# A change to a kernel

A Trainium2 kernel in raw Bass. Each change is traced through the code before it is run; then its result is given, and at the end why.

## The inputs

From the reference program:

~~~python
D_MODEL = 1024
BATCH = 1
SEQ = 256
DEPTH = 1
CHUNK = 64
CONV_A_GROUPS = 8
CONV_A_GROUP_DIM = D_MODEL // 16
CONV_A_DIM = CONV_A_GROUPS * CONV_A_GROUP_DIM
CONV_A_WIDTH = 3
DN_HEADS = 4
DN_HEAD_DIM = D_MODEL // 8
DN_DIM = DN_HEADS * DN_HEAD_DIM
DN_CONV_WIDTH = 4
MIX_DIM = CONV_A_DIM + DN_DIM
IN_PROJ_DIM = 3 * CONV_A_DIM + 4 * DN_DIM + 2 * DN_HEADS
N_GROUPS = 4
EXPERTS_PER_GROUP = 8
N_EXPERTS = N_GROUPS * EXPERTS_PER_GROUP
TOP_K = 2
EXPERT_FF = D_MODEL // 2
MOE_BLOCK = 128
EPS = 1e-6
DEPTH_2 = 2
N_EVEN = (DEPTH_2 + 1) // 2
N_ODD = DEPTH_2 // 2
RET_HEADS = 4
RET_DV = D_MODEL // 2 // RET_HEADS
RET_DK = RET_DV
ROPE_BASE = 10000.0
GLA_HEADS = 4
GLA_DV = D_MODEL // 2 // GLA_HEADS
GLA_DK = GLA_DV // 2
GLA_RANK = 16
GLA_TAU = 16.0
AB_IN = sum(AB_SIZES)
HGRN_DK = 128
HGRN_HEADS = D_MODEL // HGRN_DK
HGRN_DV = D_MODEL // HGRN_HEADS
C_IN = 4 * D_MODEL
D_FF = ((8 * D_MODEL // 3 + 255) // 256) * 256
N_EXPERTS_2 = 8
_drawn_inputs = setup_inputs
def setup_inputs(seed=0):
    out = dict(first_inputs(seed))
    for name, value in second_inputs(seed + 1).items():
        if name != "x":
            out[name + "_2"] = value
    return out
def setup_inputs(seed=0):
    import zlib
    import numpy as np
    out = dict(_drawn_inputs(seed))
    spreads = {}
    factors = {'norm_mix_g_2': 2.91,
     'norm_ffn_g_2': 9.13,
     'final_norm_g_2': 8.076,
     'gla_b_a2_2': 4.074,
     'ret_norm_g_2': 22.853,
     'gla_norm_g_2': 8.0,
     'hgrn_lb_logits_2': 8.0,
     'hgrn_norm_g_2': 30.417}
    for name, (base, spread) in spreads.items():
        noise = np.random.default_rng([zlib.crc32(name.encode()), seed]).standard_normal(out[name].shape)
        drawn = base * np.exp(spread * noise) if base else spread * noise
        out[name] = __import__('jax').numpy.asarray(drawn.astype(out[name].dtype))
    for name, factor in factors.items():
        out[name] = (out[name] * factor).astype(out[name].dtype)
    return out
~~~

## The kernel

This version passes the check below. Parts that the changes do not touch are left out, as marked.

~~~python
from contextlib import ExitStack
import concourse.bass as bass
from concourse import mybir
import numpy as np
F32 = mybir.dt.float32
F32R = mybir.dt.float32r
I32 = mybir.dt.int32
ALU = mybir.AluOpType
ACT = mybir.ActivationFunctionType
AX_X = mybir.AxisListType.X
EXP_LN = "natural_log_exp_and_others"
P = 128
T = 256
NT = T // P
D = 1024
KC = D // P
CH = 64
NCH = T // CH
H4 = 4
HC = H4 * T
PIECE = 4096
SLOTS = 7
DENSE_SLOTS = 5
TOKENS, HIS = 5, 6
LEVELS = (32, 16, 8, 4, 2, 1)
EPS = 1e-6
BIG = 1e30
C_EYE, C_GROUP, C_CAUSAL, C_BEFORE, C_IOTA, C_ROT = (n * P for n in range(6))
# ... lines 29 to 32 left out
C_HALF = C_RETK + H4
# ... lines 34 to 36 left out
CONSTS = C_SMALL_END
# ... lines 38 to 75 left out
    def step(self):
        self.n += 1
        return self.sem, 1
    def name(self, what):
        assert (self.label, what) not in self.found, (self.label, what)
        self.found[self.label, what] = self.n
    def at(self, what):
        return self.sem, self.known[self.label, what] if self.known else 1
    def last(self, back=0):
        return self.sem, self.n - back
def program(nc, known, A, upto=99):
    found = {}
    ctx = ExitStack()
    with ctx:
# ... lines 90 to 95 left out
        def two_views(name, shape, cuts):
            with ExitStack() as parts:
                rounded = [parts.enter_context(nc.sbuf_tensor(f"{name}_r{n}", [P, size], F32R))
# ... lines 99 to 102 left out
        hT = sb("hT", [P, KC, T])
        consts = sb("consts", [P, CONSTS])
# ... lines 105 to 115 left out
        before = consts[:, C_BEFORE:C_BEFORE + P]
        def level_mask(n):
            return consts[:, C_LEVEL + n * P:C_LEVEL + (n + 1) * P]
        def param(name, n=1, at=0):
            return small[:, SMALL[name] + at:SMALL[name] + at + n]
# ... lines 121 to 123 left out
        def carve_r(at, n):
            part = 0
            while at >= ARENA_CUTS[part]:
                at -= ARENA_CUTS[part]
                part += 1
            assert at + n <= ARENA_CUTS[part]
            return arena_r[part][:, at:at + n]
        def bank(b, n=1):
            return psum[:, b:b + n, :].rearrange("p b c -> p (b c)")
        def per_head(ap):
            return ap.rearrange("p (h t) -> p h t", h=H4)
        def inst(ap, h, t):
            return ap[:, h * T + t * P:h * T + t * P + P]
        def spread(mask, n=8):
            return mask.unsqueeze(1).to_broadcast([P, n, P])
# ... lines 139 to 143 left out
        landed = {part: [sem(f"{part}_landed_{s}") for s in range(SLOTS)]
                  for part in ("one", "moe1", "two", "moe2")}
        loaded_positions = sem("loaded_positions")
        out_written = sem("out_written")
        stages = ("mix1", "route1", "mix2", "ffn", "hgrn", "route2", "final")
# ... lines 149 to 153 left out
        for m in ("moe1", "moe2"):
            moe_sems[m] = {w: sem(f"{m}_{w}") for w in (
# ... lines 156 to 160 left out
        def cols(w, c0, n=512):
            return w[:, c0:c0 + n].rearrange("(k p) n -> p k n", p=P), KC, n
        def rows(w, r0, k):
            return w[r0:r0 + k * P, :].rearrange("(k p) n -> p k n", p=P), k, D
        w_in, w_out = A["w_in"][0], A["w_out"][0]
        ab_in, ab_out = A["ab_w_in_2"][0], A["ab_w_out_2"][0]
        c_in, c_out = A["c_w_in_2"][0], A["c_w_out_2"][0]
        ffn_g, ffn_u, ffn_d = A["ffn_w_gate_2"][0], A["ffn_w_up_2"][0], A["ffn_w_down_2"][0]
        FF = ffn_g.shape[1]
        FFC = FF // 256
# ... lines 171 to 178 stand in the diff
            if c:
                TWO.append((f"ffn_d{c - 1}", rows(ffn_d, (c - 1) * 256, 2)))
        TWO.append((f"ffn_d{FFC - 1}", rows(ffn_d, (FFC - 1) * 256, 2)))
        for half in range(2):
            for what, at in (("f", 1024), ("q", 0), ("i", 2048), ("g", 3072)):
                TWO.append((f"h{what}{half}", cols(c_in, at + half * 512)))
        TWO += [("out3_0", cols(c_out, 0)), ("out3_1", cols(c_out, 512))]
        order = {"one": [n for n, _ in ONE], "two": [n for n, _ in TWO]}
        def piece(part, name):
            n = order[part].index(name)
            before_ = [order[part][m] for m in range(n % DENSE_SLOTS, n + 1, DENSE_SLOTS)]
            return (ring[:, n % DENSE_SLOTS, :], landed[part][n % DENSE_SLOTS],
                    sum(32 if x.startswith("ffn_gu") else 16 for x in before_))
        def slot_of(part, name):
            return order[part].index(name) % DENSE_SLOTS
        def piece_used(name):
            stage = ("mix1" if name in order["one"] else "ffn" if name.startswith("ffn") else
                     "hgrn" if name[0] == "h" or name.startswith("out3") else "mix2")
# ... lines 197 to 211 left out
        tail_at = HC * 10
        a_pos = carve(tail_at + HC * 8, T).bitcast(I32)
        block = ctx.enter_context(nc.Block())
        @block.sync
        def _(sp):
# ... lines 217 to 222 left out
            def send_part(part, pieces, wait_before=None):
                for n, (name, view) in enumerate(pieces):
                    if part == "one" and n == 1:
                        sp.dma_start(consts[:, :], A["consts"]).then_inc(loaded_consts, 16)
# ... lines 227 to 231 left out
                    if name.startswith("ffn_gu"):
                        for half, (src, k, w) in enumerate(view):
                            sp.dma_start(ring[:, slot, :].rearrange("p (k a n) -> p k a n", a=2, n=256)[:, :, half, :],
                                         src).then_inc(landed[part][slot], 16)
# ... lines 236 to 298 left out
            for m in range(NP2):
                slot = m % SLOTS
                if m < SLOTS:
                    last = max(n for n in range(n_two) if n % DENSE_SLOTS == slot) if slot < DENSE_SLOTS else None
                    sp.wait_ge(*piece_used("hg1" if last is None else TWO[last][0]))
# ... lines 304 to 318 left out
            sp.dma_start(A["out"], hT[:, :, :]).then_inc(out_written, 16)
# ... lines 320 to 322 left out
        def norm_scalar(act, st, tag, waits):
# ... lines 324 to 332 left out
            nc.scalar.activation(RSTD, bank(7)[:, 0:T], ACT.Ln, bias=eps_col, scale=1.0 / D).then_inc(*s.step())
            act.wait_ge(*s.last())
            nc.scalar.activation(RSTD, RSTD, ACT.Exp, scale=-0.5).then_inc(*s.step())
            s.name(f"{tag}_rstd")
        def norm_tensor(pe, st, tag, waits=()):
# ... lines 338 to 346 left out
        def norm_vector(v, st, tag, gain, out, name, waits=()):
            v.wait_ge(*S[st].at(f"{tag}_rstd"))
            for w in waits:
                v.wait_ge(*w)
            for k in range(KC):
                nc.vector.scalar_tensor_tensor(out[:, k, :], xT[:, k, :], gain[:, k:k + 1], RSTD,
                                               ALU.mult, ALU.mult).then_inc(*V[st].step())
                if k == 3:
                    V[st].name(f"{name}_first")
            V[st].name(name)
# ... lines 357 to 365 left out
        def tokens_hi(act, st, tag="h"):
            for half in range(2):
                act.wait_ge(*V[st].at(tag if half else f"{tag}_first"))
                ks = slice(4 * half, 4 * half + 4)
                nc.scalar.activation(tok[0][:, ks, :], hT[:, ks, :], ACT.Copy).then_inc(*S[st].step())
                S[st].name(f"tok_hi{half}")
        def round_next(act, st, part, names, name, half):
            after = names[names.index(name) + 1]
            if not after.startswith("out"):
                weights_hi_of(act, st, part, after, (2 * half, 2 * half + 1), before=name)
        def tokens_lo(dve, st):
            for half in range(2):
                dve.wait_ge(*S[st].at(f"tok_hi{half}"))
                ks = slice(4 * half, 4 * half + 4)
                nc.vector.tensor_tensor(tok[1][:, ks, :], hT[:, ks, :], tok[0][:, ks, :].bitcast(F32), ALU.subtract)\
                    .then_inc(*V[st].step())
            V[st].name("tok_lo")
        def weights_hi_of(act, st, part, name, quarters, before=None):
            n = order[part].index(name)
            _, landed_sem, value = piece(part, name)
# ... lines 386 to 393 left out
        def weights_lo_of(pool, st, part, name, quarters=range(4)):
            n = order[part].index(name)
            w = ring[:, n % DENSE_SLOTS, :].rearrange("p (k n) -> p k n", n=512)
            lo = ring_r[n % DENSE_SLOTS][:, :].rearrange("p (k n) -> p k n", n=512)
            for q in quarters:
                pool.wait_ge(*S[st].at(f"{name}_hi{q}"))
                c = slice(q * P, (q + 1) * P)
                nc.gpsimd.tensor_tensor(lo[:, :, c], w[:, :, c], w_hi[:, :, c].bitcast(F32), ALU.subtract)\
                    .then_inc(*G[st].step())
                G[st].name(f"{name}_lo{q}")
        def project(pe, st, part, name, free, quarters=range(4)):
            lo = ring_r[slot_of(part, name)][:, :].rearrange("p (k n) -> p k n", n=512)
            b0 = 2 * (proj_count[0] % 2)
# ... lines 407 to 423 left out
        def project_rows(pe, st, part, name, free, quarters=range(4)):
            lo = ring_r[slot_of(part, name)][:, :].rearrange("p (k n) -> p k n", n=512)
            b0 = 2 * (proj_count[0] % 2)
# ... lines 427 to 445 left out
        class ProjectionFill:
            def __init__(self, proj, name):
                self.proj, self.name, self.done = proj, name, 0
            def fill(self, n):
                for _ in range(n):
                    if self.done < 4:
                        self.proj(self.name, (self.done,))
                        self.done += 1
        class OutProjection:
            def __init__(self, pe, st, part, tag, src, early, waits):
                self.pe, self.st, self.part, self.tag, self.early, self.done = pe, st, part, tag, early, 0
                self.src = src.rearrange("p (k t) -> p k t", t=T)
                self.waits = waits
            def block(self, b, chunks, first):
                wt, _, _ = piece(self.part, f"{self.tag}_{b // 4}")
                w = wt.rearrange("p (k n) -> p k n", n=512)
                for k in chunks:
                    mm = nc.tensor.matmul(bank(b // 2)[:, (b % 2) * T:(b % 2 + 1) * T],
                                          w[:, k, (b % 4) * P:(b % 4 + 1) * P], self.src[:, k, :],
                                          start=(first and k == chunks[0] and b % 2 == 0),
                                          stop=(not first and k == chunks[-1]), skip_group_check=True)
                return mm
            def fill(self, n):
                for _ in range(n):
                    if self.done == 8:
                        return
                    if self.done == 0:
                        for w in self.waits:
                            self.pe.wait_ge(*w)
                    if self.done % 4 == 0:
                        _, landed_sem, value = piece(self.part, f"{self.tag}_{self.done // 4}")
                        self.pe.wait_ge(landed_sem, value)
                    self.block(self.done, self.early, True)
                    self.done += 1
            def finish(self, ready):
                self.fill(8)
                self.pe.wait_ge(*ready)
                late = [k for k in range(KC) if k not in self.early]
                for b in range(8):
                    mm = self.block(b, late, False)
                    if b % 2:
                        mm.then_inc(*E[self.st].step())
# ... lines 488 to 494 stand in the diff
            return (lambda half: []) if n < 2 else (lambda half: marks(names[n - 2], half))
        m1_convin = carve(0, 12 * 260).rearrange("p (b t) -> p b t", t=260)
        m1_conv = carve(3120, 3 * HC)
        m1_ycat = carve(3120 + 3 * HC, KC * T)
        m1_sz = carve(3120 + 3 * HC + 2048, HC)
        base = 3120 + 3 * HC + 3072
        m1_ahx = carve(base, 4 * 260).rearrange("p (b t) -> p b t", t=260)
        m1_ab = carve(base + 1040, HC)
        m1_ac = carve(base + 2064, HC)
        base += 3088
        m1_mt = [carve(base, HC), carve(base + HC, HC)]
        m1_sq = m1_mt
        base += 2 * HC
        m1_AT = carve(base, HC)
        m1_vb, m1_kbg, m1_kd = (carve(base + HC * (1 + n), HC) for n in range(3))
        base += 4 * HC
# ... lines 511 to 514 left out
        m1_expG, m1_kb, m1_DT = (carve(HC * n, HC) for n in range(3))
        m1_LT = m1_kb
        m1_X, m1_Y, m1_U = (carve(3120 + 3 * HC + 3072 + HC * n, HC) for n in range(3))
        m1_kd2 = m1_expG
        m1_u, m1_wT = m1_mt
        m1_q, m1_k, m1_v = (m1_conv[:, n * HC:(n + 1) * HC] for n in range(3))
        gcol = {n: m1_g[:, 8 * i:8 * i + 8] for i, n in enumerate(
            ("beta", "g", "gc", "gl", "t0", "t1", "t2", "t3", "egc", "kdec0", "kdec1", "bg"))}
        def ht(ap):
            return ap.rearrange("p (h t) -> p h t", t=NT)
        def mixer1_tensor(pe):
# ... lines 526 to 531 left out
            tail = param("tail1", 64).rearrange("p (k n) -> p k n", n=8)
            for t in range(NT):
                for k in range(KC):
                    mm = nc.tensor.matmul(bank(6)[:, t * 8:t * 8 + 8], hT[:, k, t * P:(t + 1) * P], tail[:, k, :],
# ... lines 536 to 538 left out
            def proj(name, quarters=range(4)):
                project(pe, st, "one", name, free_by(st, PROJ1, name, lambda n, half: [s.at(f"{n}_{half}")]),
                        quarters)
# ... lines 542 to 567 left out
            bv = ht(gcol["beta"])
# ... lines 569 to 617 left out
            for n in range(1, len(LEVELS)):
# ... lines 619 to 633 left out
                for half in range(2):
                    pe.wait_ge(*s.at(f"U{n}_{half}"))
# ... lines 636 to 696 left out
        def mixer1_scalar(act):
# ... lines 698 to 707 left out
            nc.scalar.activation(gcol["t0"], gcol["beta"], ACT.Exp, scale=-1.0).then_inc(*s.step())
# ... lines 709 to 711 left out
            nc.scalar.activation(m1_g[:, 96:100], param("a_log", 4), ACT.Exp).then_inc(*s.step())
            s.name("gates")
            def keep(name, out, func=ACT.Copy, rounded=0):
                b0 = 2 * (PROJ1.index(name) % 2)
                for half in range(2):
                    if half >= rounded:
                        round_next(act, st, "one", PROJ1, name, half)
                    act.wait_ge(*e.at(f"{name}_{half}"))
                    nc.scalar.activation(out(half), bank(b0 + half).rearrange("p (b t) -> p b t", t=T),
                                         func).then_inc(*s.step())
                    s.name(f"{name}_{half}")
            def two(ap, half):
# ... lines 724 to 732 left out
            for n, w in enumerate("qkv"):
                nc.scalar.activation(m1_conv[:, n * HC:(n + 1) * HC], m1_conv[:, n * HC:(n + 1) * HC],
                                     ACT.Silu).then_inc(*s.step())
# ... lines 736 to 738 left out
            for n, w in enumerate("qk"):
                act.wait_ge(*s.at(f"silu_{w}"))
                nc.scalar.activation(m1_sq[n], m1_conv[:, n * HC:(n + 1) * HC], ACT.Square).then_inc(*s.step())
# ... lines 742 to 749 left out
            for n, (w, out) in enumerate((("q", m1_AT), ("k", m1_vb))):
# ... lines 751 to 753 left out
                nc.scalar.activation(out, out, ACT.Exp, scale=-0.5).then_inc(*s.step())
# ... lines 755 to 757 left out
            nc.scalar.activation(m1_sq[0], m1_ycat[:, 0:HC], ACT.Square).then_inc(*s.step())
            s.name("ya_sq")
            act.wait_ge(*e.at("ya_sum"))
            nc.scalar.activation(m1_ac, bank(2, 2), ACT.Ln, bias=eps_col, scale=1.0 / CH).then_inc(*s.step())
            s.name("ya_ln")
            act.wait_ge(*s.last())
            nc.scalar.activation(m1_ac, m1_ac, ACT.Exp, scale=-0.5).then_inc(*s.step())
# ... lines 765 to 770 left out
            for n in range(1, len(LEVELS)):
                for half in range(2):
                    act.wait_ge(*e.at(f"U{n}_{half}"))
                    if n > 1:
                        act.wait_ge(*e.at(f"Z{n - 1}_{half}"))
# ... lines 776 to 785 left out
            nc.scalar.activation(m1_X, bank(4, 2), ACT.Ln, bias=eps_col, scale=1.0 / P).then_inc(*s.step())
            act.wait_ge(*s.last())
            nc.scalar.activation(m1_X, m1_X, ACT.Exp, scale=-0.5).then_inc(*s.step())
# ... lines 789 to 805 left out
        def mixer1_vector(dve):
# ... lines 807 to 830 left out
            nc.vector.tensor_scalar(gcol["t0"], gcol["t0"], 1e37, 1.0, ALU.min, ALU.add).then_inc(*v.step())
# ... lines 832 to 839 left out
            for n, w in enumerate("qkv"):
                for half in range(2):
                    dve.wait_ge(*s.at(f"{w}_{half}"))
                for tap in range(4):
                    for b in range(4):
# ... lines 845 to 850 left out
                        else:
                            dve.wait_ge(*v.last(3))
                            nc.vector.scalar_tensor_tensor(out, m1_convin[:, blk, tap:tap + T], wt, out,
                                                           ALU.mult, ALU.add).then_inc(*v.step())
# ... lines 855 to 870 left out
            nc.vector.tensor_tensor(gcol["bg"], gcol["beta"], gcol["egc"], ALU.mult).then_inc(*v.step())
# ... lines 872 to 894 left out
            for tap in range(3):
                for b in range(4):
# ... lines 897 to 899 left out
                    else:
                        dve.wait_ge(*v.last(3))
                        nc.vector.scalar_tensor_tensor(y[:, b, :], m1_ahx[:, b, tap:tap + T], w, y[:, b, :],
                                                       ALU.mult, ALU.add).then_inc(*v.step())
            dve.wait_ge(*v.last())
            dve.wait_ge(*s.at("a_b_1"))
            nc.vector.tensor_tensor(m1_ycat[:, 0:HC], m1_ycat[:, 0:HC], m1_ab, ALU.mult).then_inc(*v.step())
# ... lines 907 to 942 left out
            for n in range(1, len(LEVELS)):
                last = n == len(LEVELS) - 1
                for half in range(2):
                    dve.wait_ge(*e.at(f"Z{n}_{half}"))
# ... lines 947 to 956 left out
            for c in range(NCH):
# ... lines 958 to 964 left out
                if c < NCH - 1:
# ... lines 966 to 968 left out
                    for h in range(H4):
# ... lines 970 to 972 left out
                        else:
                            nc.vector.scalar_tensor_tensor(m1_S[c % 2][:, hs], m1_S[(c - 1) % 2][:, hs],
                                                           m1_g[:, 100 + 4 * h + c:101 + 4 * h + c], bank(5)[:, hs],
                                                           ALU.mult, ALU.add).then_inc(*v.step())
# ... lines 977 to 980 left out
            nc.vector.scalar_tensor_tensor(yb, bank(6, 2), param("dn_g"), m1_X, ALU.mult, ALU.mult).then_inc(*v.step())
# ... lines 982 to 985 left out
        def add_residual(dve, st, tag):
            for b in range(4):
                dve.wait_ge(*E[st].at(f"{tag}_{b // 2}_{b % 2}"))
# ... lines 989 to 1003 left out
        HALF = PIECE // 2
# ... lines 1005 to 1076 left out
            def do(ins):
                ins.then_inc(*v.step())
                dve.wait_ge(*v.last())
# ... lines 1080 to 1260 left out
        def moe_scalar(act, m):
            sem_, U, per, C = m.sem, m.units, m.per, m.slots
            v = V[m.st]
            def silu(i, u):
                act.wait_ge(sem_["gate_done"], i * U + u + 1 + 1)
                act.wait_ge(sem_["hidden_done"], i * U + u + 1)
                nc.scalar.activation(x_silu, bank(m.banks(u)[0]), ACT.Silu).then_inc(sem_["silu_done"], 1)
# ... lines 1268 to 1365 left out
        def moe2_tensor(pe):
# ... lines 1367 to 1378 left out
            def gate_or_up(i, what, u):
                m_ = MOE2_ORDER.index((what, u))
                out = bank(m.banks(u)["gu".index(what)])
                for half in range(2):
# ... lines 1383 to 1385 left out
                    lo = ring_r[m_ % SLOTS][:, half * HALF:(half + 1) * HALF].rearrange("p (k n) -> p k n", n=512)
# ... lines 1387 to 1414 left out
            def down(i, u):
# ... lines 1416 to 1419 left out
                for half in range(2):
# ... lines 1421 to 1423 left out
                    lo = ring_r[m_ % SLOTS][:, half * HALF:(half + 1) * HALF].rearrange("p (f n) -> p f n", n=D)
# ... lines 1425 to 1475 left out
        def moe2_scalar(act):
# ... lines 1477 to 1492 left out
            def silu(i, u):
                act.wait_ge(sem_["gate_done"], i * U + u + 1 + 1)
                act.wait_ge(sem_["hidden_done"], i * U + u + 1)
                nc.scalar.activation(x_silu, bank(m.banks(u)[0]), ACT.Silu).then_inc(sem_["silu_done"], 1)
# ... lines 1497 to 1598 left out
        c_qt, c_kt, c_AT = (carve(HC * n, HC) for n in (2, 3, 4))
        c_kd = [carve(HC * 5, HC), carve(HC * 6, HC)]
        c_S = [carve(HC * 7, 512), carve(HC * 7 + 512, 512)]
        y_cat = carve(HC * 8, KC * T)
        c_small = carve(HC * 20, 128)
        c_decay = c_small[:, 0:16]
        c_retk = c_small[:, 16:24]
        c_lb, c_omlb = c_small[:, 24:32], c_small[:, 32:40]
        NL = len(LEVELS)
# ... lines 1608 to 1624 left out
        def gated_tensor_round(pe, x, n):
            v, tag = V[x.st], x.tag
            b0 = 4 + 2 * (n % 2)
            if n == 0:
                pe.wait_ge(*v.at(tag + "ready"))
                scores(pe, x, "r0", x.k, c_qt if x.padded else x.q, b0)
            else:
                pe.wait_ge(*v.at(f"{tag}q{n}"))
                pe.wait_ge(*G[x.st].at(f"{tag}k{n}"))
                if n >= 2:
                    pe.wait_ge(*v.at(f"{tag}taken{n - 2}"))
                scores(pe, x, f"r{n}", x.kt, c_qt, b0)
        def gated_scalar_round(act, x, n):
            s, v = S[x.st], V[x.st]
            w = x.w[n % 2]
            act.wait_ge(*v.at(f"{x.tag}d{n}"))
            nc.scalar.activation(w, w, ACT.Abs).then_inc(*s.step())
            act.wait_ge(*s.last())
            nc.scalar.activation(w, w, ACT.Exp, scale=-1.0).then_inc(*s.step())
            s.name(f"{x.tag}w{n}")
        def gated_pool_round(pool, x, n):
            pool.wait_ge(*S[x.st].at(f"{x.tag}w{n}"))
            if n >= 2:
                pool.wait_ge(*E[x.st].at(f"{x.tag}r{n - 1}"))
            nc.gpsimd.tensor_tensor(x.kt, x.k, x.w[n % 2], ALU.mult).then_inc(*G[x.st].step())
            G[x.st].name(f"{x.tag}k{n}")
# ... lines 1651 to 1660 left out
        def scaled_queries(dve, x, w, scale=1.0):
# ... lines 1662 to 1684 left out
        def take_scores(dve, x, n):
            e, v = E[x.st], V[x.st]
            b0 = 4 + 2 * (n % 2)
            dve.wait_ge(*e.at(f"{x.tag}r{n}"))
            if n == 0:
                nc.vector.tensor_tensor(blocks(c_AT), blocks(bank(b0, 2)), spread(eye), ALU.mult).then_inc(*v.step())
            else:
                mask = level_mask(n - 1).bitcast(I32).unsqueeze(1).to_broadcast([P, 8, P])
                nc.vector.copy_predicated(blocks(c_AT), mask, blocks(bank(b0, 2))).then_inc(*v.step())
            v.name(f"{x.tag}taken{n}")
            dve.wait_ge(*v.last())
        def gated_vector_end(dve, x):
# ... lines 1697 to 1699 left out
            dve.wait_ge(*G[x.st].at(f"{tag}k{NL}"))
# ... lines 1701 to 1708 left out
            nc.vector.tensor_copy(c_decay[:, 0:4 * x.nb], x.w[1][:, CH - 1::CH]).then_inc(*v.step())
            dve.wait_ge(*v.last())
        def gated_scalar_end(act, x):
            s, v = S[x.st], V[x.st]
            tag = x.tag
            act.wait_ge(*v.at(tag + "last"))
            nc.scalar.activation(x.w[1], x.g, ACT.Exp).then_inc(*s.step())
            s.name(tag + "eg")
            nc.scalar.activation(x.w[0], x.w[0], ACT.Abs).then_inc(*s.step())
            act.wait_ge(*s.last())
            nc.scalar.activation(x.w[0], x.w[0], ACT.Exp, scale=-1.0).then_inc(*s.step())
            s.name(tag + "el")
            for b in range(x.N // 512):
                act.wait_ge(*E[x.st].at(f"{tag}kr{b}"))
                for half in range(2):
                    nc.scalar.activation(c_kd[half][:, b * 512:(b + 1) * 512], bank(4 + b), ACT.Copy,
                                         scale=consts[:, C_HALF + half:C_HALF + half + 1]).then_inc(*s.step())
            s.name(tag + "kd")
# ... lines 1727 to 1730 left out
        def gated_tensor_end(pe, x, out=None):
            e, v = E[x.st], V[x.st]
            pe.wait_ge(*G[x.st].at(x.tag + "kl"))
            pe.wait_ge(*v.at(f"{x.tag}taken{NL}"))
            k_rows(pe, x, x.kt)
            attend_tensor(pe, x, out)
# ... lines 1737 to 1787 left out
        def attend_vector(dve, x, decay, meanwhile=None):
            e, s, v, tag = E[x.st], S[x.st], V[x.st], x.tag
            for c in range(NCH - 1):
                dve.wait_ge(*e.at(f"{tag}Sp{c}"))
                if c > 1:
                    dve.wait_ge(*e.at(f"{tag}o{c - 1}"))
                for h in range(H4):
                    hs = slice(h * P, (h + 1) * P)
                    if c == 0:
                        nc.vector.tensor_copy(c_S[0][:, hs], bank(4)[:, hs]).then_inc(*v.step())
                    else:
                        nc.vector.scalar_tensor_tensor(c_S[c % 2][:, hs], c_S[(c - 1) % 2][:, hs], decay(h, c),
                                                       bank(4 + c % 2)[:, hs], ALU.mult, ALU.add)\
                            .then_inc(*v.step())
                v.name(f"{tag}S{c}")
                dve.wait_ge(*v.last())
            if meanwhile:
                meanwhile()
            dve.wait_ge(*s.at(tag + "orstd"))
            nc.vector.scalar_tensor_tensor(x.y, bank(6, 2), x.gain, c_w[1], ALU.mult, ALU.mult).then_inc(*v.step())
            dve.wait_ge(*v.last())
            dve.wait_ge(*s.at(tag + "gate"))
            nc.vector.tensor_tensor(x.y, x.y, x.gate, ALU.mult).then_inc(*v.step())
            v.name(tag + "y")
            dve.wait_ge(*v.last())
        def attend_scalar(act, x):
# ... lines 1814 to 1818 left out
            nc.scalar.activation(c_w[1], bank(4, 2), ACT.Ln, bias=eps_col, scale=1.0 / P).then_inc(*s.step())
            act.wait_ge(*s.last())
            nc.scalar.activation(c_w[1], c_w[1], ACT.Exp, scale=-0.5).then_inc(*s.step())
            s.name(tag + "orstd")
        def keep_banks(act, st, name, names, base, out, func=ACT.Copy, scale=1.0, parts=range(2)):
            e, s = E[st], S[st]
            b0 = 2 * ((base + names.index(name)) % 2)
            for half in parts:
                round_next(act, st, "two", names, name, half)
                act.wait_ge(*e.at(f"{name}_{half}"))
                nc.scalar.activation(out(half), bank(b0 + half), func, scale=scale).then_inc(*s.step())
                s.name(f"{name}_{half}")
        def halves(ap):
            return lambda half: ap[:, half * 512:(half + 1) * 512]
        B2 = len(PROJ1)
        a_q, a_k, a_v, a_gate, b_v, b_gate = (carve(tail_at + HC * n, HC) for n in range(6))
        b_q, b_k, b_g = (carve(tail_at + HC * 6 + 512 * n, 512) for n in range(3))
        a_cos, a_sin = (carve(tail_at + HC * 6 + 1536 + T * n, T) for n in range(2))
        a_ang, a_turn = (carve(tail_at + HC * 8 + T * n, T) for n in (1, 2))
        b_low = carve(tail_at + HC * 9, T)
        GLA = Gated("mix2", "b", 2, b_q, b_k, b_g, b_v, b_gate, y_cat[:, HC:2 * HC], param("gla_g"))
        RET = Gated("mix2", "a", 4, a_q, a_k, None, a_v, a_gate, y_cat[:, 0:HC], param("ret_g"))
        def mixer2_tensor(pe):
            st = "mix2"
            e, s, v = E[st], S[st], V[st]
            norm_tensor(pe, st, "f")
            norm_tensor(pe, st, "n")
            pe.wait_ge(*v.at("h"))
            tail = param("tail2", 128).rearrange("p (k n) -> p k n", n=16)
            for k in range(KC):
# ... lines 1849 to 1857 stand in the diff
                mm = nc.tensor.matmul(bank(7)[:, b * T:(b + 1) * T], param("gla_w", 256)[0:16, b * P:(b + 1) * P],
# ... lines 1859 to 1893 stand in the diff
            pe.wait_ge(*v.at("ataken"))
            attend_tensor(pe, RET, out)
            out.finish(v.at("ay"))
        def mixer2_scalar(act, waits):
            st = "mix2"
            e, s, v = E[st], S[st], V[st]
            act.preload_act_table_set(EXP_LN)
            for w in waits:
                act.wait_ge(*w)
            weights_hi_of(act, st, "two", "bqk", range(4))
# ... lines 1904 to 1909 stand in the diff
            def keep(name, out, **kw):
                keep_banks(act, st, name, PROJ2, B2, out, **kw)
            for half, (name, out, scale) in enumerate((("bqk_0", b_q, 64 ** -0.5), ("bqk_1", b_k, 1.0))):
                round_next(act, st, "two", PROJ2, "bqk", half)
                act.wait_ge(*e.at(name))
                nc.scalar.activation(out, bank(2 * (B2 % 2) + half), ACT.Copy, scale=scale).then_inc(*s.step())
                s.name(name)
            act.wait_ge(*v.at("z"))
            nc.scalar.activation(c_qt[:, 0:512], c_qt[:, 0:512], ACT.Exp).then_inc(*s.step())
# ... lines 1919 to 1946 stand in the diff
                for half in range(2):
                    for h in (2 * b, 2 * b + 1):
                        nc.scalar.activation(c_kd[half][:, h * T:(h + 1) * T],
# ... lines 1950 to 1972 stand in the diff
            dve.wait_ge(loaded_positions, 16)
            do(nc.vector.tensor_copy(a_ang, a_pos))
            do(nc.vector.tensor_scalar(a_ang, a_ang, consts[:, C_FREQ:C_FREQ + 1], None, ALU.mult))
            magic = float(3 << 22)
            do(nc.vector.tensor_scalar(a_turn, a_ang, float(1 / (2 * np.pi)), magic, ALU.mult, ALU.add))
            do(nc.vector.tensor_scalar(a_turn, a_turn, -magic, None, ALU.add))
            for part in (6.28125, 0.0019340515136718750, 2 * np.pi - 6.28125 - 0.0019340515136718750):
                do(nc.vector.scalar_tensor_tensor(a_ang, a_turn, -float(part), a_ang, ALU.mult, ALU.add))
            limit = 3.1415925
            do(nc.vector.tensor_scalar(a_ang, a_ang, limit, -limit, ALU.min, ALU.max))
# ... lines 1983 to 1988 stand in the diff
            v.name("retk")
            dve.wait_ge(*e.at("z"))
            for b in range(2):
                do(nc.vector.tensor_scalar(b_g[:, b * T:(b + 1) * T], bank(7)[:, b * T:(b + 1) * T],
                                           param("gla_b", 1, b), None, ALU.add))
            nc.vector.scalar_tensor_tensor(c_qt[:, 0:512], b_g, -1.0, b_g, ALU.mult, ALU.min).then_inc(*v.step())
            v.name("z")
            dve.wait_ge(*s.at("softplus"))
            do(nc.vector.scalar_tensor_tensor(b_g, b_g, 0.0, c_qt[:, 0:512], ALU.min, ALU.subtract))
            do(nc.vector.tensor_scalar(b_g, b_g, 1.0 / 16.0, None, ALU.mult))
            cumulate(dve, GLA)
            dve.wait_ge(*v.last())
            dve.wait_ge(*s.at("bqk_1"))
            for par in range(2):
                nc.vector.tensor_scalar(parity(c_qt, par), b_q.rearrange("p (b t) -> p b t", t=T),
                                        consts[:, C_HALF + par:C_HALF + par + 1], None, ALU.mult)\
                    .then_inc(*v.step())
            v.name("bready")
# ... lines 2007 to 2022 stand in the diff
                mask = consts[:, C_RET + h * P:C_RET + (h + 1) * P].unsqueeze(1).to_broadcast([P, NT, P])
                nc.vector.tensor_tensor(at, bank(6, 2)[:, h * T:(h + 1) * T].rearrange("p (t i) -> p t i", i=P),
                                        mask, ALU.mult).then_inc(*v.step())
            v.name("ataken")
            qdec = consts[:, C_RETQ:C_RETQ + H4 * CH].rearrange("p (h i) -> p h i", h=H4)
            for c in range(NCH):
                cs = slice(c * CH, (c + 1) * CH)
                nc.vector.tensor_tensor(per_head(c_qt)[:, :, cs], per_head(a_q)[:, :, cs], qdec, ALU.mult)\
                    .then_inc(*v.step())
            v.name("aqd")
            attend_vector(dve, RET, lambda h, c: CHUNK_DECAY[h])
            for n in range(2):
                ffn_weights_lo(dve, n)
            add_residual(dve, st, "out2")
        def cumulate(dve, x):
            v = V[x.st]
            for c in range(x.N // CH):
                g = x.g[:, c * CH:(c + 1) * CH]
                nc.vector.tensor_tensor_scan(g, ones[:, 0:CH], g, 0.0, ALU.mult, ALU.add).then_inc(*v.step())
# ... lines 2042 to 2051 left out
        def ffn_unit(n):
            what, c = F_UNITS[n]
            name = f"ffn_d{c}" if what == "d" else f"ffn_gu{c}"
            slot = slot_of("two", name)
            _, landed_sem, value = piece("two", name)
# ... lines 2057 to 2065 left out
            return (*views, (landed_sem, value), f"{name}_{1 if what == 'd' else a}")
        def ffn_tensor(pe):
# ... lines 2068 to 2071 left out
            def gate_or_up(n, a, c):
                _, lo, hi, _, name = ffn_unit(n)
# ... lines 2074 to 2080 left out
            def down(n, c):
                _, lo, hi, _, name = ffn_unit(n)
# ... lines 2083 to 2106 left out
        def ffn_scalar(act):
            st = "ffn"
            e, s, v = E[st], S[st], V[st]
            def split(n):
                src, _, hi, landed_at, _ = ffn_unit(n)
# ... lines 2112 to 2122 left out
            def after(what, c):
                if what == "g":
# ... lines 2125 to 2127 left out
                    nc.scalar.activation(f_silu[c % 2], bank(2 * (c % 2)), ACT.Silu).then_inc(*s.step())
# ... lines 2129 to 2133 left out
            act.wait_ge(*V["mix2"].at("ay"))
# ... lines 2135 to 2139 left out
        def ffn_weights_lo(dve, n):
            src, lo, hi, _, _ = ffn_unit(n)
            dve.wait_ge(*S["ffn"].at(f"w_hi{n}"))
            nc.vector.tensor_tensor(lo, src, hi.bitcast(F32), ALU.subtract).then_inc(*V["ffn"].step())
            V["ffn"].name(f"w_lo{n}")
        def ffn_vector(dve):
# ... lines 2146 to 2156 left out
            def after(what, c):
# ... lines 2158 to 2178 left out
        for half in range(2):
# ... lines 2180 to 2182 left out
        def hgrn_tensor(pe):
# ... lines 2184 to 2187 left out
            def proj(name, quarters=range(4)):
                (project_rows if name[1] == "i" else project)(
                    pe, st, "two", name, free_by(st, PROJ3, name, lambda n, half: [s.at(f"{n}_{half}")]), quarters)
# ... lines 2191 to 2209 left out
        def hgrn_scalar(act):
# ... lines 2211 to 2219 left out
            def keep(half, what, out, **kw):
                keep_banks(act, st, f"h{what}{half}", PROJ3, B3, out, **kw)
# ... lines 2222 to 2238 left out
            nc.scalar.activation(HG[1].q, HG[1].q, ACT.Silu).then_inc(*s.step())
            s.name("hq1_silu")
            nc.scalar.activation(HG[0].gate, HG[0].gate, ACT.Silu).then_inc(*s.step())
# ... lines 2242 to 2249 left out
            for n in range(1, NL + 1):
                gated_scalar_round(act, HG[1], n)
                if n == 2:
                    nc.scalar.activation(HG[1].gate, HG[1].gate, ACT.Silu).then_inc(*s.step())
# ... lines 2254 to 2257 left out
        def hgrn_pool(pool):
            def lo(name, quarters=range(4)):
                weights_lo_of(pool, "hgrn", "two", name, quarters)
# ... lines 2261 to 2276 left out
        def hgrn_vector(dve):
            st = "hgrn"
            e, s, v = E[st], S[st], V[st]
            def do(ins):
                ins.then_inc(*v.step())
                dve.wait_ge(*v.last())
# ... lines 2283 to 2309 left out
            def forget_end(half):
# ... lines 2311 to 2317 left out
                for h in range(H4):
                    hs = slice(h * T, (h + 1) * T)
                    n = half * H4 + h
                    nc.vector.tensor_scalar(x.g[:, hs], x.g[:, hs], c_omlb[:, n:n + 1], c_lb[:, n:n + 1],
                                            ALU.mult, ALU.add).then_inc(*v.step())
# ... lines 2323 to 2362 left out
        def _(pe):
# ... lines 2364 to 2383 left out
        def _(act):
# ... lines 2385 to 2404 left out
        def _(pool):
# ... lines 2406 to 2413 left out
        def _(dve):
# ... lines 2415 to 2436 left out
def laid_out(inputs):
# ... lines 2438 to 2447 left out
    parts = {
# ... lines 2449 to 2465 left out
def write_out(nc, known, arrays, upto=99):
    A = {n: nc.dram_tensor(f"in_{n}", a.shape, mybir.dt.from_np(a.dtype), kind="ExternalInput").ap()
         for n, a in arrays.items()}
    A["out"] = nc.dram_tensor("out_0", (P, KC, T), F32, kind="ExternalOutput").ap()
# ... lines 2470 to 2481 left out
~~~

## The check

Each version is built for the chip and then run in the instruction-level simulator with its race detector on. The run must end, and the outputs must be finite and agree with the reference within bounds. A version can fail by a data race, a semaphore race, a deadlock, NaN or inf, wrong values, a read of memory that it has not written, or a refusal by the build. The simulator fills memory that was never written with NaN and refuses most reads of bytes that still belong to an earlier tile. The race detector takes semaphore waits and drains, with what follows from them, as order. Queue order serves between TensorE's matmuls and transposes, except in the row-tile case below; on another engine it does not order a compute instruction's write after an earlier compute instruction's read, whatever the distance. It also counts as data races, when nothing orders them, two engines on one PSUM bank and 32-partition quadrant, reads included; two matmuls from different row tiles of one tiling mode into one bank and quadrant; and two Pool instructions in which different Q7 cores both read or both write the same 16 partitions, the cores being counted from each operand's start partition. A wait on an engine's compute instruction covers its earlier compute instructions. Most reads of SBUF or PSUM bytes last written under another tensor's name are refused, padding included.

## Change 1, to the kernel above

~~~diff
--- before.py
+++ after.py
@@ -171,8 +171,8 @@
         ONE = [("q", cols(w_in, 1536)), ("k", cols(w_in, 2048)), ("v", cols(w_in, 2560)),
                ("a_h", cols(w_in, 0)), ("a_c", cols(w_in, 1024)), ("a_b", cols(w_in, 512)),
                ("z", cols(w_in, 3072)), ("out1_0", cols(w_out, 0)), ("out1_1", cols(w_out, 512))]
-        TWO = [("bqk", cols(ab_in, 2048)), ("aq", cols(ab_in, 0)), ("ak", cols(ab_in, 512)),
-               ("bv", cols(ab_in, 2560)), ("av", cols(ab_in, 1024)), ("bg", cols(ab_in, 3072)),
+        TWO = [("bqk", cols(ab_in, 2048)), ("bv", cols(ab_in, 2560)), ("aq", cols(ab_in, 0)),
+               ("ak", cols(ab_in, 512)), ("bg", cols(ab_in, 3072)), ("av", cols(ab_in, 1024)),
                ("ag", cols(ab_in, 1536)), ("out2_0", cols(ab_out, 0)), ("out2_1", cols(ab_out, 512))]
         for c in range(FFC):
             TWO.append((f"ffn_gu{c}", (cols(ffn_g, c * 256, 256), cols(ffn_u, c * 256, 256))))
@@ -488,7 +488,7 @@
                         E[self.st].name(f"{self.tag}_{b // 4}_{b % 4 // 2}")
                 proj_count[0] += 2
         PROJ1 = ["q", "k", "v", "a_h", "a_c", "a_b", "z", "out1_0", "out1_1"]
-        PROJ2 = ["bqk", "aq", "ak", "bv", "av", "bg", "ag", "out2_0", "out2_1"]
+        PROJ2 = ["bqk", "bv", "aq", "ak", "bg", "av", "ag", "out2_0", "out2_1"]
         PROJ3 = [f"h{w}{half}" for half in range(2) for w in "fqig"] + ["out3_0", "out3_1"]
         def free_by(st, names, name, marks):
             n = names.index(name)
@@ -1849,9 +1849,15 @@
                 mm = nc.tensor.matmul(bank(6)[0:16, 0:T], tail[:, k, :], hT[:, k, :], start=(k == 0), stop=(k == KC - 1))
             mm.then_inc(*e.step())
             e.name("low")
-            def proj(name, rows_=False):
+            def proj(name, quarters=range(4), rows_=False):
                 (project_rows if rows_ else project)(
-                    pe, st, "two", name, free_by(st, PROJ2, name, lambda n, half: [s.at(f"{n}_{half}")]))
+                    pe, st, "two", name, free_by(st, PROJ2, name, lambda n, half: [s.at(f"{n}_{half}")]), quarters)
+            def rotate(x, name):
+                for half in range(2):
+                    mm = nc.tensor.matmul(bank(6 + half), consts[:, C_ROT:C_ROT + P], x[:, half * 512:(half + 1) * 512],
+                                          start=True, stop=True)
+                mm.then_inc(*e.step())
+                e.name(name)
             proj("bqk")
             pe.wait_ge(*s.at("low"))
             for b in range(2):
@@ -1859,35 +1865,28 @@
                                       b_low[0:16, :], start=True, stop=True)
             mm.then_inc(*e.step())
             e.name("z")
-            proj("aq")
+            proj("bv", rows_=True)
             gated_tensor_round(pe, GLA, 0)
-            proj("ak")
-            gated_tensor_round(pe, GLA, 1)
-            proj("bv", True)
-            gated_tensor_round(pe, GLA, 2)
-            proj("av", True)
-            gated_tensor_round(pe, GLA, 3)
-            proj("bg")
-            gated_tensor_round(pe, GLA, 4)
-            proj("ag")
-            gated_tensor_round(pe, GLA, 5)
-            gated_tensor_round(pe, GLA, 6)
-            gated_tensor_end(pe, GLA)
-            pe.wait_ge(*s.at("ag_1"))
-            for half in range(2):
-                mm = nc.tensor.matmul(bank(half), consts[:, C_ROT:C_ROT + P], a_q[:, half * 512:(half + 1) * 512],
-                                      start=True, stop=True)
-            mm.then_inc(*e.step())
-            e.name("rotq")
-            for half in range(2):
-                mm = nc.tensor.matmul(bank(2 + half), consts[:, C_ROT:C_ROT + P], a_k[:, half * 512:(half + 1) * 512],
-                                      start=True, stop=True)
-            mm.then_inc(*e.step())
-            e.name("rotk")
+            n = 1
+            for name in ("aq", "ak", "bg"):
+                for half in range(2):
+                    proj(name, (2 * half, 2 * half + 1))
+                    gated_tensor_round(pe, GLA, n)
+                    n += 1
+            pe.wait_ge(*s.at("aq_1"))
+            pe.wait_ge(*v.at(f"btaken{NL - 1}"))
+            rotate(a_q, "rotq")
+            proj("av", (0, 1), True)
+            pe.wait_ge(*s.at("ak_1"))
+            pe.wait_ge(*v.at("q_rotated"))
+            rotate(a_k, "rotk")
+            proj("av", (2, 3), True)
+            pe.wait_ge(*v.at("k_rotated"))
+            gated_tensor_end(pe, GLA, ProjectionFill(proj, "ag"))
             pe.wait_ge(*v.at("rotated"))
             pe.wait_ge(*v.at("by"))
             scores(pe, RET, "r0", a_k, a_q, 6)
-            out = OutProjection(pe, st, "two", "out2", y_cat, range(4, 8), [])
+            out = OutProjection(pe, st, "two", "out2", y_cat, range(4, 8), [s.at("ag_0"), s.at("ag_1"), s.at("av_1")])
             out.fill(2)
             pe.wait_ge(*s.at("borstd"))
             k_rows(pe, RET, a_k)
@@ -1904,6 +1903,11 @@
             norm_scalar(act, st, "f", [])
             norm_scalar(act, st, "n", [v.at("x")])
             tokens_hi(act, st)
+            act.wait_ge(*v.at("angles"))
+            nc.scalar.activation(a_sin, a_ang, ACT.Sin).then_inc(*s.step())
+            nc.scalar.activation(a_cos, a_turn, ACT.Sin).then_inc(*s.step())
+            s.name("sincos")
+            act.preload_act_table_set(EXP_LN)
             act.wait_ge(*e.at("low"))
             nc.scalar.activation(b_low[0:16, :], bank(6)[0:16, 0:T], ACT.Copy).then_inc(*s.step())
             s.name("low")
@@ -1919,28 +1923,22 @@
             act.wait_ge(*s.last())
             nc.scalar.activation(c_qt[:, 0:512], c_qt[:, 0:512], ACT.Ln, bias=1.0).then_inc(*s.step())
             s.name("softplus")
-            gated_scalar_round(act, GLA, 1)
-            keep("aq", halves(a_q))
-            gated_scalar_round(act, GLA, 2)
-            keep("ak", halves(a_k), scale=float(P) ** -0.5)
-            gated_scalar_round(act, GLA, 3)
             keep("bv", halves(b_v))
             s.name("bv")
-            gated_scalar_round(act, GLA, 4)
+            n = 1
+            for name, out, kw in (("aq", a_q, {}), ("ak", a_k, {"scale": float(P) ** -0.5}), ("bg", b_gate, {})):
+                for part in range(2):
+                    gated_scalar_round(act, GLA, n)
+                    keep(name, halves(out), parts=(part,), **kw)
+                    n += 1
+            act.wait_ge(*s.last())
+            nc.scalar.activation(b_gate, b_gate, ACT.Silu).then_inc(*s.step())
+            s.name("bgate")
+            act.preload_act_table_set(EXP_LN)
+            gated_scalar_end(act, GLA)
             keep("av", halves(a_v))
             s.name("av")
-            gated_scalar_round(act, GLA, 5)
-            gated_scalar_round(act, GLA, 6)
-            keep("bg", halves(b_gate), func=ACT.Silu)
-            s.name("bgate")
-            keep("ag", halves(a_gate), func=ACT.Silu)
-            s.name("agate")
-            act.wait_ge(*v.at("angles"))
-            nc.scalar.activation(a_sin, a_ang, ACT.Sin).then_inc(*s.step())
-            nc.scalar.activation(a_cos, a_turn, ACT.Sin).then_inc(*s.step())
-            s.name("sincos")
-            act.preload_act_table_set(EXP_LN)
-            gated_scalar_end(act, GLA)
+            keep("ag", halves(a_gate))
             attend_scalar(act, GLA)
             for b in range(2):
                 act.wait_ge(*e.at(f"akr{b}"))
@@ -1950,23 +1948,30 @@
                                              bank(4 + b)[:, (h % 2) * T:(h % 2 + 1) * T], ACT.Copy,
                                              scale=c_retk[:, half * 4 + h:half * 4 + h + 1]).then_inc(*s.step())
             s.name("akd")
+            nc.scalar.activation(a_gate, a_gate, ACT.Silu).then_inc(*s.step())
+            s.name("agate")
+            act.preload_act_table_set(EXP_LN)
             attend_scalar(act, RET)
         def mixer2_pool(pool):
-            names = PROJ2[:-2]
-            for name in names[:3]:
-                weights_lo_of(pool, "mix2", "two", name)
-            for n in range(1, NL + 1):
+            def lo(name, quarters=range(4)):
+                weights_lo_of(pool, "mix2", "two", name, quarters)
+            lo("bqk")
+            lo("bv")
+            lo("aq", (0, 1))
+            n = 1
+            for name, after in (("aq", "ak"), ("ak", "bg"), ("bg", "av")):
                 gated_pool_round(pool, GLA, n)
-                if n + 2 < len(names):
-                    weights_lo_of(pool, "mix2", "two", names[n + 2])
+                lo(name, (2, 3))
+                gated_pool_round(pool, GLA, n + 1)
+                lo(after, (0, 1))
+                n += 2
+            lo("av", (2, 3))
             gated_pool_end(pool, GLA)
+            lo("ag")
         def mixer2_vector(dve):
             st = "mix2"
             e, s, v = E[st], S[st], V[st]
             norm_vector(dve, st, "f", param("final_g", 8), xT, "x")
-            dve.wait_ge(*v.last())
-            norm_vector(dve, st, "n", param("mix2_g", 8), hT, "h")
-            tokens_lo(dve, st)
             def do(ins):
                 ins.then_inc(*v.step())
                 dve.wait_ge(*v.last())
@@ -1983,6 +1988,8 @@
             do(nc.vector.scalar_tensor_tensor(a_turn, a_ang, -1.0, a_ang, ALU.mult, ALU.min))
             nc.vector.tensor_scalar(a_turn, a_turn, float(np.pi / 2), None, ALU.add).then_inc(*v.step())
             v.name("angles")
+            norm_vector(dve, st, "n", param("mix2_g", 8), hT, "h")
+            tokens_lo(dve, st)
             for half in range(2):
                 do(nc.vector.tensor_scalar(c_retk[:, half * 4:half * 4 + 4], consts[:, C_RETK:C_RETK + 4],
                                            consts[:, C_HALF + half:C_HALF + half + 1], None, ALU.mult))
@@ -2007,16 +2014,18 @@
             for n in range(NL + 1):
                 gated_vector_round(dve, GLA, n)
             gated_vector_end(dve, GLA)
-            attend_vector(dve, GLA, lambda h, c: c_decay[:, (h // 2) * 4 + c:(h // 2) * 4 + c + 1])
             dve.wait_ge(*s.at("sincos"))
-            for x, b0, name in ((a_q, 0, "rotq"), (a_k, 2, "rotk")):
-                dve.wait_ge(*e.at(name))
+            turned = y_cat[:, 0:HC]
+            for x, name in ((a_q, "q"), (a_k, "k")):
+                dve.wait_ge(*e.at(f"rot{name}"))
+                nc.vector.tensor_tensor(per_head(turned), per_head(bank(6, 2)), a_sin.unsqueeze(1).to_broadcast([P, H4, T]),
+                                        ALU.mult).then_inc(*v.step())
+                v.name(f"{name}_rotated")
                 do(nc.vector.tensor_tensor(per_head(x), per_head(x), a_cos.unsqueeze(1).to_broadcast([P, H4, T]),
                                            ALU.mult))
-                do(nc.vector.tensor_tensor(per_head(c_kt), per_head(bank(b0, 2)),
-                                           a_sin.unsqueeze(1).to_broadcast([P, H4, T]), ALU.mult))
-                do(nc.vector.tensor_tensor(x, x, c_kt, ALU.add))
+                do(nc.vector.tensor_tensor(x, x, turned, ALU.add))
             v.name("rotated")
+            attend_vector(dve, GLA, lambda h, c: c_decay[:, (h // 2) * 4 + c:(h // 2) * 4 + c + 1])
             dve.wait_ge(*e.at("ar0"))
             for h in range(H4):
                 at = c_AT[:, h * T:(h + 1) * T].rearrange("p (t i) -> p t i", i=P)
~~~

### Trace

1. The hunks.
   - `TWO` and `PROJ2` become bqk, bv, aq, ak, bg, av, ag, out2_0, out2_1. This touches ring slots n % 5 and the `landed` counts.
   - PE `proj` takes quarters. `rotate` writes banks 6 and 7. Half-projections alternate with gated rounds, `ag` becomes a `ProjectionFill`, and `OutProjection` gets three waits.
   - ACT moves the Sin pair early, splits the keeps, and runs both gate Silus in place.
   - Pool halves its lo work.
   - DVE computes the angles before norm "n" and rotates before GLA's attend, using `turned = y_cat[:, 0:HC]`.

2. Ring slots. bqk 0, bv 1, aq 2, ak 3, bg 4, av 0, ag 1, out2_0 2, out2_1 3, ffn_gu0 4, ffn_gu1 0. `piece` counts from `order`, so its values follow the list. Both lists agree and PE consumes in that order. Slot 2 gets out2_0 after aq, and slot 4 gets ffn_gu0 after bg, both finished before `out.fill(2)`. No cycle in the refills.

3. Projection banks. B2 = len(PROJ1) = 9, so `keep_banks` uses 2*((9+i)%2): bqk 2-3, bv 0-1, aq 2-3, ak 0-1, bg 2-3, av 0-1, ag 2-3. The projection order matches. `free_by` waits for names[n-2]: av waits on ak, ag on bg, both kept earlier. The increment of `proj_count` in the split projections is in left-out lines; HGRN's `proj` takes quarters through the same functions, row form included.

4. First trip across engines. ACT rounds bv while keeping bqk, and aq while keeping bv. Pool does lo bqk, bv, aq(0,1), then k1, which needs w1. ACT reaches round 1 after keep bv, which needs only PE's bv, whose lo is already done. PE runs bv, round 0, aq(0,1), round 1. No wait points backwards.

5. Middle trip. ACT: w3, keep ak part 0 (rounds bg 0,1 after `ak_0`), w4, keep ak part 1 (rounds bg 2,3). Pool: k3, lo ak(2,3), k4, lo bg(0,1). ak_hi2 and hi3 come from keep aq part 1, ahead of w3. PE: ak(0,1), r3, ak(2,3), r4. Each lo is available before PE asks for it.

6. Last trip. ACT: w6, keep bg part 1 (rounds av 2,3). Pool: k5, lo bg(2,3), k6, lo av(0,1), lo av(2,3), end. PE: bg(2,3), r6. Can ACT's keep bg part 1 starve r6? It waits for `bg_1`, issued before r6, and w6 precedes it. The loop drains.

7. Can `rotate` collide in banks 6-7? Odd rounds use b0 = 6; the last is r5. PE waits `btaken{NL-1}` = btaken5, which is the read of those banks. r6 sits in 4-5. The a_k rotation waits `q_rotated`, attached after DVE's read of `bank(6, 2)`, and PE waits `k_rotated` before `gated_tensor_end`. Both reuses of the pair are ordered.

8. Rotation data. PE reads a_q after `s.at("aq_1")` and DVE overwrites a_q after `e.at("rotq")`. The write of `turned` has no wait of its own, but the following `do` waits `v.last()`, covering it before the add. The second trip writes `turned` only after the first add's wait. The a_cos and a_sin reads follow the `sincos` wait. `turned` is HC*8..HC*9, while GLA.y is the upper half of y_cat, and OutProjection's early chunks 4..7 read only that half. c_kt is no longer overwritten, which matters because `k_rows` still reads it.

9. Does moving the rotation before attend form a cycle? DVE's `gated_vector_end` needs k6 and, as far as shown, ACT's eg, which `gated_scalar_end` issues together with el. ACT emits these before waiting `bkr0`. PE reaches kr after `k_rotated`; before that it needs av's lo, which Pool made before `gated_pool_end`. ACT then makes kd and keeps av. The chain ends.

10. The ag fill. Its lo follows `gated_pool_end` on Pool and needs ag_hi, made by keep av after ACT's kd. kd needs kr, issued before `attend_tensor`. A fill may thus wait but does not close that loop. ACT then blocks in `keep("ag")` until `ag_1`, with `attend_scalar(GLA)` behind it. If `attend_tensor` waited for the squares of attend_scalar before its fourth fill, this would hang. Those lines are left out. `ProjectionFill` is a class of the passing code taking single quarters, capped at four; the printed part shows no such wait, so this stays a risk.

11. In-place Silus. b_gate has an explicit `act.wait_ge(*s.last())`. a_gate has none beside it. Does anything complete the ag copies first? `attend_scalar(GLA)` contains `act.wait_ge(*s.last())` between Ln and Exp, and a wait covers earlier ACT instructions. The ag copies precede that Ln, so the read is ordered. `agate` is named before `attend_scalar(RET)`, and DVE waits it after `aorstd`.

12. The removed DVE wait between norms. Norm "n" reads xT written by norm "f". The angle code's `do` calls wait `v.last()` after later increments, so xT is covered. ACT's norm "n" waits `v.at("x")` itself. Angles precede norm "n" on DVE, and ACT wants `angles` after `tokens_hi`, so the queues agree.

13. Early sin and cos. a_cos and a_sin are tail_at + HC*6 + 1536..2047. b_q, b_k, b_g end at +1536, and a_ang and a_turn start at HC*8+256. No overlap with b_low at HC*9. Where norm "n" keeps its squares is not printed, so overlap with a_ang cannot be excluded or shown. Sin's inputs were clamped as before. `preload_act_table_set(EXP_LN)` returns before softplus; the Trainium skill's "ScalarE: Activation LUTs" warns that a missing function gives wrong values, and a back-end pass places loads for each activation anyway.

14. OutProjection banks 0-3. The last readers are keep av (0-1) and keep ag (2-3). Its new waits `ag_0`, `ag_1`, `av_1` cover both. RET's scores in 6-7 wait `by`; `k_rows` in 4-5 waits `borstd`. Both the `rotated` and `by` waits are kept. c_retk was written before `z`, which ACT awaited.

15. Row projection halves. `proj("av", (0, 1), True)` passes rows_ third, as in the new signature; `proj("bv", rows_=True)` is by keyword. Keeps with `parts=(part,)` name each half once, so the uniqueness assert in `name` holds.

16. Weighing. No printed line yields a race, a cycle or a wrong value. The riskiest new access is `rotate` on banks 6-7, closed by `btaken{NL - 1}`, `q_rotated` and `k_rotated`. The remaining doubt is a hang around the ag fill inside the unseen `attend_tensor`, then a race with unseen norm scratch. The forecast is a pass.

Verdict before the run: it passes the check (chance of passing: 79 in 100).

### Result

The version passed the check.

## Why change 1 passed

A near version deadlocked:

~~~text
DeadlockException: Deadlock detected!
simulate(): machine quiescent with 29 timeline(s) still parked — deadlock:
  core 0 I-156: parked on SemWait { wait: SyncWait { sync_type: semaphore, id: 149, ant_name: Some("mix2_tensor"), wait_mode: sem_ge_imm, wait_value: Some(37), wait_reg: None }, receive_overhead_ns: 0 }
  core 0 I-2433: parked on SemWait { wait: SyncWait { sync_type: semaphore, id: 135, ant_name: Some("mix2_vector"), wait_mode: sem_ge_imm, wait_value: Some(75), wait_reg: None }, receive_overhead_ns: 29 }
[cut]
~~~

From that version to this one:

~~~diff
--- before.py
+++ after.py
@@ -1936,7 +1936,7 @@
             s.name("bgate")
             act.preload_act_table_set(EXP_LN)
+            gated_scalar_end(act, GLA)
             keep("av", halves(a_v))
             s.name("av")
-            gated_scalar_end(act, GLA)
             keep("ag", halves(a_gate))
             attend_scalar(act, GLA)
~~~

The weak point is ACT's order around `gated_scalar_end(act, GLA)`. It must stand before `keep("av", halves(a_v))`, as here. The `v.at("q_rotated")` that PE awaits before `rotate(a_k, "rotk")` and `proj("av", (2, 3), True)` comes from DVE after `gated_vector_end`. That step uses ACT's exponential named `eg`; its wait on it is in left-out lines. `gated_scalar_end` issues `eg` and `el` before its own wait for `bkr0`, so DVE can rotate and PE can finish av and reach `k_rows`.

The near version put `keep("av", ...)` first. Its second half waits for `av_1`. PE issues that only after `q_rotated`, DVE is behind `eg`, and ACT has not issued it: a cycle of three engines. The message shows one instruction parked on `mix2_tensor` for 37 and another on `mix2_vector` for 75. Likely these are SP's wait for `av_1`, before it refills ring slot 0, and PE's wait for `q_rotated`; the message does not name the engines and is cut. The deciding rule is from the code: each engine meets the waits in its stream in order. The only lines that differ are the place of `gated_scalar_end`.

The trace in hindsight. The forecast was right. Step 9 decided it: "ACT emits these before waiting `bkr0`", and only then "makes kd and keeps av". It did not say outright that the reverse order of keep and end would close a cycle, but it walked the same chain. Step 9 rests on left-out waits in `gated_vector_end`; step 3 on unseen `proj_count` increments; step 10 on unseen `attend_tensor`; step 13 on unseen norm scratch. The pass settles the doubt of step 10 (no hang in the ag fill) and of step 13 as far as the race detector and the values show; what the chip does is not run.

To carry over. When a projection's second half is moved behind a wait on another engine's result, check that the engine keeping that half has already issued what the result depends on, since a keep placed before it closes a cycle.
